# A change to a kernel

A Trainium2 kernel in Tile. Each change is traced through the code before it is run; then its result is given, and at the end why.

## The inputs

From the reference program:

~~~python
D_MODEL = 1024
BATCH = 1
SEQ = 256
DEPTH = 2
N_MIXERS = 2
N_RG_LAYERS = (DEPTH + 1) // 2
N_NSA_LAYERS = DEPTH // 2
RMS_EPS = 1e-6
D_FF = 4 * D_MODEL
D_RNN = D_MODEL
RG_BLOCKS = 4
RG_BLOCK_W = D_RNN // RG_BLOCKS
CONV_W = 4
RG_C = 8.0
N_HEADS = 16
HEAD_DIM = D_MODEL // N_HEADS
N_KV_GROUPS = 4
HEADS_PER_GROUP = N_HEADS // N_KV_GROUPS
CMP_LEN = 32
CMP_STRIDE = 16
CMP_RATIO = CMP_LEN // CMP_STRIDE
SLC_LEN = 64
N_SELECT = 16
WINDOW = 512
Q_BLOCK = 128
Q_COLS = N_HEADS * HEAD_DIM
KV_COLS = N_KV_GROUPS * HEAD_DIM
GATE_COLS = 3 * N_HEADS
NSA_IN_COLS = Q_COLS + 6 * KV_COLS + GATE_COLS
ALIBI_MAX = 8.0
NEG_INF = -1e30
FORCE_BONUS = 1e4
kernel_name = 'hybrid_rglru_nsa_trunk'
~~~

The reference program's inputs, by name, type and shape:

~~~text
x: float32 [1, 256, 1024]
norm_mix: float32 [2, 1024]
norm_ffn: float32 [2, 1024]
norm_final: float32 [1024]
rg_w_in: float32 [1, 1024, 2048]
rg_conv_w: float32 [1, 4, 1024]
rg_conv_b: float32 [1, 1024]
rg_w_a: float32 [1, 4, 256, 256]
rg_b_a: float32 [1, 1024]
rg_w_x: float32 [1, 4, 256, 256]
rg_b_x: float32 [1, 1024]
rg_lambda: float32 [1, 1024]
rg_w_out: float32 [1, 1024, 1024]
nsa_w_in: float32 [1, 1024, 2608]
nsa_b_gate: float32 [1, 48]
nsa_pe_k: float32 [1, 32, 64]
nsa_pe_v: float32 [1, 32, 64]
nsa_w1_k: float32 [1, 2048, 64]
nsa_w2_k: float32 [1, 64, 64]
nsa_w1_v: float32 [1, 2048, 64]
nsa_w2_v: float32 [1, 64, 64]
nsa_w_out: float32 [1, 1024, 1024]
mlp_w_up: float32 [2, 1024, 4096]
mlp_w_down: float32 [2, 4096, 1024]
~~~

## The kernel

This version passes the check below. Parts that the changes do not touch are left out, as marked.

~~~python
from contextlib import ExitStack
import numpy as np
import concourse.bass as bass
import concourse.tile as tile
from concourse import mybir
from concourse._compat import with_exitstack
F32 = mybir.dt.float32
F32R = mybir.dt.float32r
AF = mybir.ActivationFunctionType
OP = mybir.AluOpType
AX = mybir.AxisListType
PSUM = bass.MemoryType.PSUM
P = 128
S = 256
D = 1024
KC = D // P
NF = 32
NH = 16
NEG = -1e30
EPS = 1e-6
NVCOL = 560
NB = 15
NCP = 16
V_GM, V_GF, V_GL = 0, 16, 32
V_CW, V_CB, V_BA, V_BX, V_LAM = 40, 72, 80, 88, 96
V_PEK, V_PEV, V_BG = 104, 120, 136
V_N = 184
C_ID, C_D0, C_D1, C_DC, C_MC, C_BM, C_QS, C_SL = 0, 128, 256, 512, 544, 576, 584, 592
C_N = 608
# ... lines 30 to 46 left out
def mlp_pieces(i):
    return [("up%d" % i, m) for m in range(NF)] + [("dn%d" % i, m * 4 + j) for m in range(8) for j in range(4)]
def piece_cols(name):
    return 2 * NVCOL if name == "v" else 1024
@with_exitstack
def trunk_kernel(ctx: ExitStack, tc: tile.TileContext, x_in, vec_in, const_in, w2_in, wts, out):
# ... lines 53 to 55 left out
    consts = ctx.enter_context(tc.tile_pool(name="consts", bufs=1))
    xpool = ctx.enter_context(tc.tile_pool(name="xres", bufs=1))
    hpool = ctx.enter_context(tc.tile_pool(name="hsplit", bufs=1))
    raw = ctx.enter_context(tc.tile_pool(name="raw", bufs=5))
    wsp = ctx.enter_context(tc.tile_pool(name="wsplit", bufs=7))
    spool = ctx.enter_context(tc.tile_pool(name="stats", bufs=1))
# ... lines 62 to 65 left out
    WMAX = 2 * NVCOL
    def issue(parts=1):
        i = state["dma"]
        if i >= len(order):
            return
        n = piece_cols(order[i][0])
        t = raw.tile([P, WMAX], F32, name="raw", tag="raw")
        src = wts[offs[i]:offs[i + 1]].rearrange("(p n) -> p n", p=P)
        for a in range(0, n, n // parts):
            nc.sync.dma_start(t[:, a:a + n // parts], src[:, a:a + n // parts])
        raws[i] = t
        state["dma"] += 1
    def split_hi(eng=None):
# ... lines 79 to 84 left out
        hi = wsp.tile([P, WMAX], F32R, name="whi", tag="whi")
        lo = wsp.tile([P, WMAX], F32R, name="wlo", tag="wlo")
# ... lines 87 to 91 left out
        state["split"] += 1
    def split_lo(eng=None):
        i = state["lo"]
        if i >= state["split"]:
            return
        n = piece_cols(order[i][0])
        hi, lo = ready[i]
        (eng or dve).tensor_tensor(lo[:, :n], raws.pop(i)[:, :n], hi[:, :n].bitcast(F32), op=OP.subtract)
        state["lo"] += 1
    deferred = []
    def later(fn):
        deferred.append(fn)
    def flush():
        todo, deferred[:] = deferred[:], []
        for fn in todo:
            fn()
    def tick(lo=None, hi=None):
        split_lo(lo)
        flush()
        split_hi(hi)
    def get(name, idx):
        i = state["get"]
        assert order[i] == (name, idx), (order[i], name, idx)
        state["get"] += 1
        assert state["lo"] > i
        return ready.pop(i)
    def mm3(ps, wh, wl, xh, xl, start, stop):
        pe.matmul(ps, wh, xh, start=start, stop=False)
        pe.matmul(ps, wh, xl, start=False, stop=False)
        pe.matmul(ps, wl, xh, start=False, stop=stop)
    vec = consts.tile([P, V_N], F32, name="vec")
    xt = xpool.tile([P, KC, S], F32, name="xt")
    nc.scalar.dma_start(vec, vec_in)
    nc.sync.dma_start(xt[:, 0:2], x_in[:, 0:2])
    issue(2)
    for k in (2, 4, 6):
        nc.scalar.dma_start(xt[:, k:k + 2], x_in[:, k:k + 2])
    for _ in range(3):
        issue()
    cst = consts.tile([P, C_N], F32, name="cst")
    w2raw = consts.tile([64, 192], F32, name="w2raw")
    ones = consts.tile([P, P], F32, name="ones")
    pool.memset(ones, 1.0)
    epst = consts.tile([P, 1], F32, name="epst")
    pool.memset(epst, EPS)
    hh = hpool.tile([P, KC, S], F32R, name="hh")
    hl = hpool.tile([P, KC, S], F32R, name="hl")
    acc = spool.tile([P, S], F32, name="acc")
    rstd = spool.tile([P, S + 2], F32, name="rstd")
    def chunk_stats(m):
        if m == 0:
            pool.tensor_tensor(acc, xt[:, 0], xt[:, 0], op=OP.mult)
        else:
            sq = spool.tile([P, S], F32, name="sq", tag="sq", bufs=2)
            pool.tensor_tensor(sq, xt[:, m], xt[:, m], op=OP.mult)
            pool.tensor_tensor(acc, acc, sq, op=OP.add)
    def chunk_h(m, gcol):
        g = vec[:, gcol + m:gcol + m + 1]
        act.activation(hh[:, m], xt[:, m], AF.Identity, scale=g)
        dve.scalar_tensor_tensor(hl[:, m], xt[:, m], g, hh[:, m].bitcast(F32), op0=OP.mult, op1=OP.subtract)
    def stats_mm(ps, natural=False):
        pe.matmul(ps[:, :S], ones, acc, start=True, stop=True)
        if natural:
            for i in range(2):
                pe.matmul(ps[:, S + i:S + i + 1], acc[:, i * P:(i + 1) * P], ones[:, 0:1], start=True, stop=True)
    def stats_fin(ps, natural=False):
        n = S + 2 if natural else S
        act.activation(rstd[:, :n], ps[:, :n], AF.Sqrt, bias=epst, scale=1.0 / D)
        dve.reciprocal(rstd[:, :n], rstd[:, :n])
    rs = rstd[:, :S]
    def proj(z, name, idx, kk=None, after_first=None):
        wh, wl = get(name, idx)
        for k in range(KC):
            w = slice(k * P, (k + 1) * P)
            mm3(z, wh[:, w], wl[:, w], hh[:, k], hl[:, k], k == 0, k == KC - 1)
    def residual(z, m):
        dve.tensor_tensor(xt[:, m], xt[:, m], z, op=OP.add)
    def split_first():
        hi = wsp.tile([P, WMAX], F32R, name="whi", tag="whi")
        lo = wsp.tile([P, WMAX], F32R, name="wlo", tag="wlo")
        r = raws.pop(0)
        for a in (0, 512):
            w = slice(a, a + 512)
            dve.tensor_copy(hi[:, w], r[:, w])
            dve.tensor_tensor(lo[:, w], r[:, w], hi[:, w].bitcast(F32), op=OP.subtract)
            yield
        ready[0] = (hi, lo)
        state["split"] = state["lo"] = 1
    with tc.tile_pool(name="x2", bufs=1) as x2p:
        x2 = x2p.tile([P, KC, S], F32, name="x2")
# ... lines 182 to 200 left out
    with ExitStack() as ph:
        rg = ph.enter_context(tc.tile_pool(name="rg", bufs=1))
        tmp = ph.enter_context(tc.tile_pool(name="rgtmp", bufs=2))
        zps = ph.enter_context(tc.tile_pool(name="rgz", bufs=6, space=PSUM))
        sps = ph.enter_context(tc.tile_pool(name="rgs", bufs=1, space=PSUM))
        lam = vec[:, V_LAM:V_LAM + 8]
        sp = rg.tile([P, 8], F32, name="sp")
        nsp = rg.tile([P, 8], F32, name="nsp")
        e8 = rg.tile([P, 8], F32, name="e8")
        s8 = rg.tile([P, 8], F32, name="s8")
        s2 = rg.tile([P, 8], F32, name="s2")
        ac = rg.tile([P, 8], F32, name="ac")
        dve.scalar_tensor_tensor(e8, lam, -1.0, lam, op0=OP.mult, op1=OP.max)
        act.activation(e8, e8, AF.Exp, scale=-1.0)
        dve.tensor_scalar(s8, e8, 2.0, None, op0=OP.add)
        dve.reciprocal(s8, s8)
        dve.tensor_tensor(s8, s8, e8, op=OP.mult)
        dve.tensor_tensor(s2, s8, s8, op=OP.mult)
        NT = 9
        dve.tensor_scalar(ac, s2, 1.0 / (2 * NT + 1), 1.0 / (2 * NT - 1), op0=OP.mult, op1=OP.add)
        for j in range(NT - 2, -1, -1):
            dve.tensor_tensor(ac, ac, s2, op=OP.mult)
            dve.tensor_scalar(ac, ac, 1.0 / (2 * j + 1), None, op0=OP.add)
        dve.tensor_tensor(ac, ac, s8, op=OP.mult)
        dve.tensor_scalar(sp, lam, -1.0, 0.0, op0=OP.mult, op1=OP.max)
        dve.scalar_tensor_tensor(sp, ac, 2.0, sp, op0=OP.mult, op1=OP.add)
        dve.tensor_scalar(nsp, sp, -8.0, None, op0=OP.mult)
        dve.tensor_scalar(sp, sp, 8.0, None, op0=OP.mult)
        st = sps.tile([P, 512], F32, name="st", tag="st")
        r_t, i_t, t_t, a_t, y_t = ({} for _ in range(5))
        xb, xbh, xbl = {}, {}, {}
        def rtile(d, key, name, bufs=8, dt=F32):
            d[key] = rg.tile([P, S], dt, name=name, tag=name, bufs=bufs)
            return d[key]
        def xb_chunk(m):
            z = zps.tile([P, S], F32, name="z", tag="z")
            proj(z, "in", 8 + m)
            if m == 0:
                stats_mm(st)
                stats_fin(st)
            tick(pool if m in (1, 2, 4, 5, 7) else None)
            xp = tmp.tile([P, S + 3], F32, name="xp", tag="xp")
            pool.memset(xp[:, :3], 0.0)
            dve.tensor_tensor(xp[:, 3:], z, rs, op=OP.mult)
            c = rtile(xb, m, "xb", bufs=8)
            cw = lambda i: vec[:, V_CW + i * 8 + m:V_CW + i * 8 + m + 1]
            act.activation(c, xp[:, 3:], AF.Identity, bias=vec[:, V_CB + m:V_CB + m + 1], scale=cw(3))
            def conv():
                for i in range(3):
                    dve.scalar_tensor_tensor(c, xp[:, i:i + S], cw(i), c, op0=OP.mult, op1=OP.add)
                hi, lo = rtile(xbh, m, "xbh", dt=F32R), rtile(xbl, m, "xbl", dt=F32R)
                dve.tensor_copy(hi, c)
                dve.tensor_tensor(lo, c, hi.bitcast(F32), op=OP.subtract)
            later(conv)
        def gate_block(b):
            wh, wl = get("gate", b)
            for mo in range(2):
                m = 2 * b + mo
                for which in range(2):
                    z = zps.tile([P, S], F32, name="z", tag="z")
                    for k in range(2):
                        o = ((which * 2 + mo) * 2 + k) * P
                        mm3(z, wh[:, o:o + P], wl[:, o:o + P], xbh[2 * b + k], xbl[2 * b + k], k == 0, k == 1)
                    if which == 0:
                        act.activation(rtile(r_t, m, "r", bufs=8), z, AF.Sigmoid, bias=vec[:, V_BA + m:V_BA + m + 1])
                    else:
                        act.activation(rtile(i_t, m, "i"), z, AF.Sigmoid, bias=vec[:, V_BX + m:V_BX + m + 1])
                pool.tensor_tensor(i_t[m], i_t[m], xb[m], op=OP.mult)
                act.activation(rtile(t_t, m, "t"), r_t[m], AF.Tanh, scale=sp[:, m:m + 1])
            tick(pool)
        def lru_exp(ms):
            for m in ms:
                a_t[m] = r_t[m]
                act.activation(a_t[m], r_t[m], AF.Exp, scale=nsp[:, m:m + 1])
                a2 = tmp.tile([P, S], F32, name="a2", tag="a2")
                pool.tensor_tensor(a2, a_t[m], a_t[m], op=OP.mult)
                dve.scalar_tensor_tensor(t_t[m], a2, 1.0, t_t[m], op0=OP.add, op1=OP.mult)
        def lru_scan(ms):
            for m in ms:
                act.activation(t_t[m], t_t[m], AF.Sqrt)
                dve.tensor_tensor(i_t[m], i_t[m], t_t[m], op=OP.mult)
                dve.tensor_tensor_scan(t_t[m], a_t[m], i_t[m], 0.0, op0=OP.mult, op1=OP.add)
        def y_chunk(m, eng=None):
            z = zps.tile([P, S], F32, name="z", tag="z")
            proj(z, "in", m)
            tick(eng)
            dve.tensor_tensor(rtile(y_t, m, "y"), z, rs, op=OP.mult)
        ph_, pl_ = {}, {}
        def y_gelu(ms):
            for m in ms:
                act.activation(y_t[m], y_t[m], AF.Gelu_apprx_tanh)
                dve.tensor_tensor(y_t[m], y_t[m], t_t[m], op=OP.mult)
                hi, lo = rtile(ph_, m, "xbh", dt=F32R), rtile(pl_, m, "xbl", dt=F32R)
                dve.tensor_copy(hi, y_t[m])
                dve.tensor_tensor(lo, y_t[m], hi.bitcast(F32), op=OP.subtract)
        for m in range(8):
            xb_chunk(m)
        gate_block(0)
        gate_block(1)
        lru_exp(range(0, 4))
        y_chunk(0)
        lru_scan(range(0, 4))
        gate_block(2)
        gate_block(3)
        lru_exp(range(4, 8))
        y_chunk(1, pool)
        lru_scan(range(4, 8))
        y_chunk(2, pool)
        y_chunk(3)
        y_chunk(4, pool)
        y_gelu(range(0, 4))
        y_chunk(5)
# ... lines 313 to 316 left out
        for m in range(8):
            z = zps.tile([P, S], F32, name="z", tag="z")
            wh, wl = get("out", m)
            for k in range(KC):
                w = slice(k * P, (k + 1) * P)
                mm3(z, wh[:, w], wl[:, w], ph_[k], pl_[k], k == 0, k == KC - 1)
            tick()
            residual(z, m)
            chunk_h(m, V_GF)
            chunk_stats(m)
    def mlp(layer, epilogue):
        with ExitStack() as ph:
            up = ph.enter_context(tc.tile_pool(name="up%d" % layer, bufs=1))
            tmp = ph.enter_context(tc.tile_pool(name="mtmp%d" % layer, bufs=2))
            zps = ph.enter_context(tc.tile_pool(name="mz%d" % layer, bufs=6, space=PSUM))
            sps = ph.enter_context(tc.tile_pool(name="ms%d" % layer, bufs=1, space=PSUM))
            uh = [up.tile([P, S], F32R, name="uh", tag="uh", bufs=NF) for _ in range(NF)]
            ul = [up.tile([P, S], F32R, name="ul", tag="ul", bufs=NF) for _ in range(NF)]
            st = sps.tile([P, 512], F32, name="st", tag="st")
            for m in range(NF):
                z = zps.tile([P, S], F32, name="z", tag="z")
                proj(z, "up%d" % layer, m)
                if m == 0:
                    stats_mm(st)
                    stats_fin(st)
                tick()
                t = tmp.tile([P, S], F32, name="t", tag="t")
                dve.scalar_tensor_tensor(t, z, 0.0, rs, op0=OP.max, op1=OP.mult)
                u = tmp.tile([P, S], F32, name="u", tag="u")
                act.activation(u, t, AF.Square)
                act.activation(uh[m], t, AF.Square)
                later(lambda u=u, m=m: dve.tensor_tensor(ul[m], u, uh[m].bitcast(F32), op=OP.subtract))
            for m in range(8):
                z = zps.tile([P, S], F32, name="z", tag="z")
                for j in range(4):
                    wh, wl = get("dn%d" % layer, m * 4 + j)
                    for k in range(8):
                        w = slice(k * P, (k + 1) * P)
                        mm3(z, wh[:, w], wl[:, w], uh[j * 8 + k], ul[j * 8 + k],
                            j == 0 and k == 0, j == 3 and k == 7)
                    tick()
                residual(z, m)
                epilogue(m)
    def to_mix(m):
        chunk_h(m, V_GM + 8)
        chunk_stats(m)
    mlp(0, to_mix)
    with ExitStack() as ph:
        at = ph.enter_context(tc.tile_pool(name="at", bufs=1))
        fps = ph.enter_context(tc.tile_pool(name="fz", bufs=2, space=PSUM))
        kh = at.tile([P, 4, 2 * S + NCP], F32R, name="kh")
        kl = at.tile([P, 4, 2 * S + NCP], F32R, name="kl")
        pool.memset(kl.bitcast(F32), 0.0)
        vh = at.tile([P, 2, 2, S], F32R, name="vh")
        vl = at.tile([P, 2, 2, S], F32R, name="vl")
        gts = at.tile([P, 2, NH, 3], F32, name="gts")
        bdh = [at.tile([P, 512], F32R, name="bdh%d" % p) for p in range(2)]
        bdl = [at.tile([P, 512], F32R, name="bdl%d" % p) for p in range(2)]
        identf = cst[:, C_ID:C_ID + P]
        idr = at.tile([P, P], F32R, name="idr")
        dmr = at.tile([P, P + S], F32R, name="dmr")
# ... lines 378 to 381 left out
        def qchunk(c, z):
            t = at.tile([P, S], F32, name="qt", tag="t", bufs=2)
            dve.scalar_tensor_tensor(t, z, cst[:, C_QS + c:C_QS + c + 1], rs, op0=OP.mult, op1=OP.mult)
            a = sa[c] = at.tile([P, S], F32R, name="sa", tag="sa", bufs=6)
            b = sb[c] = at.tile([P, S], F32R, name="sb", tag="sb", bufs=6)
            act.copy(a[:64], t[:64])
            act.copy(b[64:], t[64:])
            def lo():
                dve.tensor_tensor(a[64:], t[:64], a[:64].bitcast(F32), op=OP.subtract)
                dve.tensor_tensor(b[:64], t[64:], b[64:].bitcast(F32), op=OP.subtract)
            later(lo)
        def kchunk(gp, br, z):
            t = at.tile([P, S], F32, name="kt", tag="t", bufs=2)
            dve.tensor_tensor(t, z, rs, op=OP.mult)
            cs = slice(br * S, (br + 1) * S)
            for hf in range(2):
                own, oth = slice(hf * 64, hf * 64 + 64), slice(64 - hf * 64, 128 - hf * 64)
                g = gp * 2 + hf
                act.copy(kh[own, g, cs], t[own])
                act.copy(kh[oth, g, cs], t[own])
                def lo(own=own, g=g):
                    dve.tensor_tensor(kl[own, g, cs], t[own], kh[own, g, cs].bitcast(F32), op=OP.subtract)
                later(lo)
        with ExitStack() as pre:
            ct = pre.enter_context(tc.tile_pool(name="ct", bufs=1))
            pps = pre.enter_context(tc.tile_pool(name="pre_ps", bufs=1, space=PSUM))
            st = pps.tile([P, 512], F32, name="st", tag="m", bufs=2)
            ZW = 62
            def compress_z(zf, gp, z):
                for hf in range(2):
                    g = gp * 2 + hf
                    own = slice(hf * 64, hf * 64 + 64)
                    dst = zf[:, g * NB:(g + 1) * NB].rearrange("p n l -> p (n l)")
                    dve.tensor_tensor(dst[:64], z[own, :240], rs[own, :240], op=OP.mult)
                    dve.tensor_tensor(dst[64:], z[own, 16:], rs[own, 16:], op=OP.mult)
            def compress_split(which, zf):
                pecol = V_PEK if which == 0 else V_PEV
                pool.tensor_copy(zf[:, 60], vec[:, pecol:pecol + 16])
                pool.memset(zf[:, 61], 0.0)
                zh = ct.tile([P, ZW, 16], F32R, name="zh", tag="zh%d" % which)
                zl = ct.tile([P, ZW, 16], F32R, name="zl", tag="zl%d" % which)
                act.copy(zh, zf)
                dve.tensor_tensor(zl, zf, zh.bitcast(F32), op=OP.subtract)
                return zh, zl
            def compress_mm(which, zh, zl):
                wh, wl = get("w1k" if which == 0 else "w1v", 0)
                hp = pps.tile([64, 512], F32, name="hp", tag="m", bufs=2)
                for l in range(16):
                    w = slice(l * 64, (l + 1) * 64)
                    mm3(hp[:, :ZW], wh[:, w], wl[:, w], zh[:, :, l], zl[:, :, l], l == 0, l == 15)
                tick()
                cb = ct.tile([64, 2], F32, name="cb", tag="cb%d" % which)
                dve.tensor_copy(cb, hp[:, 60:62])
                hid = ct.tile([64, 4, NCP], F32, name="hid", tag="hid%d" % which)
                pool.memset(hid, 0.0)
                act.activation(hid[:, :, :NB], hp[:, :60].rearrange("p (g n) -> p g n", g=4),
                               AF.Gelu_apprx_tanh, bias=cb[:, 0:1])
                return hid
            w2h = ct.tile([64, 192], F32R, name="w2h")
            w2l = ct.tile([64, 192], F32R, name="w2l")
            act.copy(w2h, w2raw)
            dve.tensor_tensor(w2l, w2raw, w2h.bitcast(F32), op=OP.subtract)
            def kc_out(hid):
                h_h = ct.tile([64, 4 * NCP], F32R, name="hkh")
                h_l = ct.tile([64, 4 * NCP], F32R, name="hkl")
# ... lines 447 to 449 left out
                o = pps.tile([P, 4 * NCP], F32, name="kco", tag="m", bufs=2)
# ... lines 451 to 453 left out
                for hf in range(2):
                    own = slice(hf * 64, hf * 64 + 64)
                    dve.tensor_tensor(kl[own, hf::2, 2 * S:], o4[own, hf::2],
                                      kh[own, hf::2, 2 * S:].bitcast(F32), op=OP.subtract)
            def vc_out(hid):
                rep = ct.tile([64, 4, 4, NCP], F32R, name="hvh")
                repl = ct.tile([64, 4, 4, NCP], F32R, name="hvl")
                hb = hid[:, :, None, :].to_broadcast([64, 4, 4, NCP])
                for g in range(4):
                    hb = hid[:, g, None, :].to_broadcast([64, 4, NCP])
                    act.copy(rep[:, g], hb)
                    dve.tensor_tensor(repl[:, g], hb, rep[:, g].bitcast(F32), op=OP.subtract)
                for p in range(2):
                    lh = rep[:, 2 * p:2 * p + 2].rearrange("p g c n -> p (g c n)")
                    ll = repl[:, 2 * p:2 * p + 2].rearrange("p g c n -> p (g c n)")
                    o = pps.tile([P, 64], F32, name="vco", tag="m", bufs=2)
                    mm3(o, lh, ll, w2h[:, P:], w2l[:, P:], True, True)
                    bd = ct.tile([P, 8, 64], F32, name="bd", tag="bd")
                    dve.tensor_tensor(bd, o[:, None, :].to_broadcast([P, 8, 64]),
                                      cst[:, C_BM:C_BM + 8, None].to_broadcast([P, 8, 64]), op=OP.mult)
                    bf = bd.rearrange("p j e -> p (j e)")
                    act.copy(bdh[p], bf)
                    dve.tensor_tensor(bdl[p], bf, bdh[p].bitcast(F32), op=OP.subtract)
            zks = []
            for i, nm in enumerate(("ck", "cv")):
                zf = ct.tile([P, ZW, 16], F32, name="zf", tag="zf")
                for gp in range(2):
                    z = fps.tile([P, S], F32, name="z", tag="z")
                    proj(z, nm, gp)
                    if i == 0 and gp == 0:
                        stats_mm(st, True)
                        stats_fin(st, True)
                    tick()
                    compress_z(zf, gp, z)
                zks.append(compress_split(i, zf))
            zk, zv = zks
            for br, nm in enumerate(("ks", "kw")):
                z = fps.tile([P, S], F32, name="z", tag="z")
                proj(z, nm, 0)
                tick()
                kchunk(0, br, z)
            vz = [[pps.tile([P, 512], F32, name="vz", tag="vz%d%d" % (h, b)) for b in range(2)] for h in range(2)]
            for i in range(4):
                wh, wl = get("v", i)
                for kk in range(2):
                    k = 2 * i + kk
                    for h in range(2):
                        ts_ = slice(h * P, (h + 1) * P)
                        for b, (c0, n) in enumerate(((0, S + 48), (S + 48, S))):
                            ws = slice(kk * NVCOL + c0, kk * NVCOL + c0 + n)
                            ps = vz[h][b][:, :n]
                            pe.matmul(ps, hh[:, k, ts_], wh[:, ws], start=(k == 0), stop=False)
                            pe.matmul(ps, hh[:, k, ts_], wl[:, ws], start=False, stop=False)
                            pe.matmul(ps, hl[:, k, ts_], wh[:, ws], start=False, stop=(k == KC - 1))
                tick()
            for h in range(2):
                rc = rstd[:, S + h:S + h + 1]
                dve.scalar_tensor_tensor(gts[:, h].rearrange("p a b -> p (a b)"), vz[h][0][:, S:S + 48], rc,
                                         vec[:, V_BG:V_BG + 48], op0=OP.mult, op1=OP.add)
                for b in range(2):
                    act.activation(vh[:, h, b], vz[h][b][:, :S], AF.Identity, scale=rc)
                    dve.scalar_tensor_tensor(vl[:, h, b], vz[h][b][:, :S], rc, vh[:, h, b].bitcast(F32),
                                             op0=OP.mult, op1=OP.subtract)
            gflat = gts.rearrange("p h a b -> p (h a b)")
            hid_k = compress_mm(0, *zk)
            for c in range(4):
                z = fps.tile([P, S], F32, name="z", tag="z")
                proj(z, "q", c)
                tick()
                qchunk(c, z)
                if c == 0:
# ... lines 525 to 530 left out
        at2 = ph.enter_context(tc.tile_pool(name="at2", bufs=1))
        s0p = ph.enter_context(tc.tile_pool(name="s0p", bufs=1, space=PSUM))
        s1p = ph.enter_context(tc.tile_pool(name="s1p", bufs=1, space=PSUM))
        app = ph.enter_context(tc.tile_pool(name="app", bufs=1, space=PSUM))
        oh = [at2.tile([P, S], F32R, name="oh", tag="oh", bufs=8) for _ in range(8)]
        ol = [at2.tile([P, S], F32R, name="ol", tag="ol", bufs=8) for _ in range(8)]
# ... lines 537 to 539 left out
        def cmp_softmax(p):
            sc = app.tile([P, 8, 2, NCP], F32, name="sc", tag="ct")
            for c in range(4):
                for hf in range(2):
                    x = (sb if hf else sa)[4 * p + c]
                    g = 2 * p + hf
                    for qc in range(2):
                        o = sc[:, hf * 4 + c, qc]
                        qs = slice(qc * P, (qc + 1) * P)
                        pe.matmul(o, x[:, qs], kh[:, g, 2 * S:], start=True, stop=False)
                        pe.matmul(o, x[:, qs], kl[:, g, 2 * S:], start=False, stop=True)
            s = at2.tile([P, 8, 2, NCP], F32, name="cs", tag="cs", bufs=1)
            dc = cst[:, None, C_DC:C_DC + 32].to_broadcast([P, 8, 32])
            mc = cst[:, None, C_MC:C_MC + 32].to_broadcast([P, 8, 32])
            sl = cst[:, C_SL + 8 * p:C_SL + 8 * p + 8, None].to_broadcast([P, 8, 32])
            f3 = lambda t: t.rearrange("p j q n -> p j (q n)")
            f2 = lambda t: t.rearrange("p j q n -> p (j q) n")
            dve.tensor_tensor(f3(s), f3(sc), dc, op=OP.add)
            mx = at2.tile([P, 16], F32, name="cmx", tag="cmx", bufs=1)
            dve.tensor_reduce(mx, f2(s), axis=AX.X, op=OP.max)
            dve.tensor_tensor(f2(s), f2(s), mx[:, :, None].to_broadcast([P, 16, NCP]), op=OP.subtract)
            dve.tensor_tensor(f3(s), f3(s), sl, op=OP.mult)
            act.activation(f3(s), f3(s), AF.Exp)
            dve.tensor_tensor(f3(s), f3(s), mc, op=OP.mult)
            dve.tensor_reduce(mx, f2(s), axis=AX.X, op=OP.add)
            dve.tensor_scalar(mx, mx, 1e-30, None, op0=OP.max)
            dve.reciprocal(mx, mx)
            for g in range(2):
                h0 = (2 * p + g) * 4
                dve.tensor_tensor(mx[:, g * 8:(g + 1) * 8].rearrange("p (c q) -> p c q", c=4),
                                  mx[:, g * 8:(g + 1) * 8].rearrange("p (c q) -> p c q", c=4),
                                  gts[:, :, h0:h0 + 4, 0].rearrange("p q c -> p c q"), op=OP.mult)
            sq_ = at2.tile([P, 2, 8, NCP], F32, name="cs2", tag="cs2", bufs=1)
            for qc in range(2):
                dve.tensor_tensor(sq_[:, qc], s[:, :, qc],
                                  mx.rearrange("p (j q) -> p j q", q=2)[:, :, qc, None].to_broadcast([P, 8, NCP]),
                                  op=OP.mult)
            return sq_
        def cmp_transpose(p, sq_):
            ct_ = app.tile([P, S], F32, name="ctp", tag="ct")
            for qc in range(2):
                pe.transpose(ct_[:, qc * P:(qc + 1) * P], sq_[:, qc].rearrange("p j n -> p (j n)"), identf)
            pch[p] = at2.tile([P, S], F32R, name="pch", tag="pch", bufs=2)
            pcl[p] = at2.tile([P, S], F32R, name="pcl", tag="pcl", bufs=2)
            act.copy(pch[p], ct_)
            dve.tensor_tensor(pcl[p], ct_, pch[p].bitcast(F32), op=OP.subtract)
        def scores(s):
            p, c, hf = heads[s]
            g = 2 * p + hf
            h = g * 4 + c
            slope = float(2.0 ** (-8.0 * (h + 1) / 16))
            x = (sb if hf else sa)[4 * p + c]
            mx = at2.tile([P, 8], F32, name="mx", tag="mx", bufs=2)
            sm = at2.tile([P, 8], F32, name="sm", tag="sm", bufs=3)
            pt = at2.tile([P, 6 * P], F32, name="pt", tag="pt", bufs=3)
            pt_[s] = (pt, sm, h)
            for qc in range(2):
                nk = (qc + 1) * P
                sp_ = (s1p if qc else s0p).tile([P, 2, nk], F32, name="s%d" % qc, tag="s")
                qs = slice(qc * P, (qc + 1) * P)
                krow = lambda t, r: t[r, g, :2 * S].rearrange("p (b k) -> p b k", b=2)[:, :, :nk]
                dm = dmr[:, qc * P:qc * P + nk]
                pe.matmul(sp_, x[:, qs], krow(kh, slice(0, P)), start=True, stop=False)
                pe.matmul(sp_, x[:, qs], krow(kl, slice(0, P)), start=False, stop=False)
                pe.matmul(sp_, idr, dm[:, None, :].to_broadcast([P, 2, nk]), start=False, stop=True)
                mq = mx[:, 2 * qc:2 * qc + 2]
                dve.tensor_reduce(mq, sp_, axis=AX.X, op=OP.max)
                dve.tensor_scalar(mq, mq, -slope, None, op0=OP.mult)
                for b in range(2):
                    o = (qc * 2 * P) + b * nk
                    act.activation(pt[:, o:o + nk], sp_[:, b], AF.Exp, bias=mx[:, 2 * qc + b:2 * qc + b + 1],
                                   scale=slope, accum_out=sm[:, 2 * qc + b:2 * qc + b + 1])
        def rescale(s):
            pt, sm, h = pt_[s]
            dve.tensor_scalar(sm[:, :4], sm[:, :4], 1e-30, None, op0=OP.max)
            dve.reciprocal(sm[:, :4], sm[:, :4])
            s2_ = sm[:, :4].rearrange("p (q b) -> p q b", q=2)
            dve.tensor_tensor(s2_, s2_, gts[:, :, h, 1:3], op=OP.mult)
            for qc in range(2):
                nk = (qc + 1) * P
                v = pt[:, qc * 2 * P:qc * 2 * P + 2 * nk].rearrange("p (b k) -> p b k", b=2)
                pool.tensor_tensor(v, v, sm[:, 2 * qc:2 * qc + 2, None].to_broadcast([P, 2, nk]), op=OP.mult)
        def transposes(s):
            pt, _, _ = pt_.pop(s)
            pth_[s], ptl_[s] = [], []
            for b in range(2):
                tp = app.tile([P, 3 * P], F32, name="tp", tag="tp%d" % b)
                for i, o in enumerate((b * P, 2 * P + b * S, 2 * P + b * S + P)):
                    pe.transpose(tp[:, i * P:(i + 1) * P], pt[:, o:o + P], identf)
                hi = at2.tile([P, 3 * P], F32R, name="pth", tag="pth", bufs=4)
                lo = at2.tile([P, 3 * P], F32R, name="ptl", tag="ptl", bufs=4)
                act.copy(hi, tp)
                dve.tensor_tensor(lo, tp, hi.bitcast(F32), op=OP.subtract)
                pth_[s].append(hi)
                ptl_[s].append(lo)
        def pv(s):
            p, c, hf = heads[s]
            g = 2 * p + hf
            j = hf * 4 + c
            cc = 4 * p + c
            o = app.tile([64, S], F32, name="o", tag="o")
            b64 = slice(j * 64, (j + 1) * 64)
            mm3(o, bdh[p][:, b64], bdl[p][:, b64], pch[p], pcl[p], True, False)
            gs = slice(g * 64, (g + 1) * 64)
            for b in range(2):
                hi, lo = pth_[s][b], ptl_[s][b]
                mm3(o, vh[:, 0, b, gs], vl[:, 0, b, gs], hi[:, :S], lo[:, :S], False, False)
                mm3(o[:, P:], vh[:, 1, b, gs], vl[:, 1, b, gs], hi[:, S:], lo[:, S:], False, b == 1)
            own = slice(hf * 64, hf * 64 + 64)
            act.copy(oh[cc][own], o)
            dve.tensor_tensor(ol[cc][own], o, oh[cc][own].bitcast(F32), op=OP.subtract)
        fillers = []
        def add_proj(name, idx, done):
            box = {}
            def part(i):
                def run():
                    if i == 0:
                        box["w"] = get(name, idx)
                        box["z"] = fps.tile([P, S], F32, name="z", tag="z")
                    wh, wl = box["w"]
                    for k in (2 * i, 2 * i + 1):
                        w = slice(k * P, (k + 1) * P)
                        mm3(box["z"], wh[:, w], wl[:, w], hh[:, k], hl[:, k], k == 0, k == KC - 1)
                    if i == 3:
                        tick()
                        done(box["z"])
                return run
            fillers.extend(part(i) for i in range(4))
        for br, nm in enumerate(("ks", "kw")):
            add_proj(nm, 1, lambda z, br=br: kchunk(1, br, z))
        for c in range(4, 8):
            add_proj("q", c, lambda z, c=c: qchunk(c, z))
        obox = {}
        def out_part(half, m, done):
            def part(i):
                def run():
                    key = (half, m // 2)
                    if key not in obox:
                        obox[key] = get("o%d" % half, m // 2)
                    if i == 0:
                        obox["z"] = fps.tile([P, S], F32, name="z", tag="z")
                    wh, wl = obox[key]
                    for kk in (2 * i, 2 * i + 1):
                        o = (m % 2) * 512 + kk * P
                        k = half * 4 + kk
                        mm3(obox["z"], wh[:, o:o + P], wl[:, o:o + P], oh[k], ol[k], kk == 0, kk == 3)
                    if i == 1:
                        if m % 2:
                            tick()
                        done(obox["z"])
                return run
            return [part(0), part(1)]
        late = []
        for m in range(8):
            late += out_part(0, m, lambda z, m=m: residual(z, m))
        def fill(n):
            for _ in range(n):
                if fillers:
                    fillers.pop(0)()
        sqs = {}
        quota = {**{s: 3 for s in range(8)}, **{s: 2 for s in range(11, 19)}}
        for s in range(19):
            if s < 16:
                scores(s)
            if s in (0, 8):
                flush()
                sqs[s // 8] = cmp_softmax(s // 8)
            if s == 11:
                fillers += late
            nf = quota.get(s, 0)
            fill((nf + 1) // 2)
            if 1 <= s <= 16:
                rescale(s - 1)
            if 2 <= s <= 17:
                transposes(s - 2)
            if s in (2, 10):
                cmp_transpose(s // 8, sqs[s // 8])
            fill(nf // 2)
            if s >= 3:
                pv(s - 3)
        fill(99)
        for m in range(8):
            for f in out_part(1, m, lambda z, m=m: residual(z, m)):
                f()
            chunk_h(m, V_GF + 8)
            chunk_stats(m)
    fin = ctx.enter_context(tc.tile_pool(name="fin", bufs=1))
    xg = fin.tile([P, KC, S], F32, name="xg")
    sq7 = fin.tile([P, S], F32, name="sq7")
    def to_final(m):
        if m < KC - 1:
            chunk_stats(m)
        else:
            dve.tensor_tensor(sq7, xt[:, m], xt[:, m], op=OP.mult)
        act.activation(xg[:, m], xt[:, m], AF.Identity, scale=vec[:, V_GL + m:V_GL + m + 1])
    mlp(1, to_final)
    fp = ctx.enter_context(tc.tile_pool(name="finps", bufs=1, space=PSUM))
    st = fp.tile([P, 512], F32, name="st")
    pe.matmul(st[:, :S], ones, acc, start=True, stop=False)
    pe.matmul(st[:, :S], ones, sq7, start=False, stop=True)
    stats_fin(st)
    rb = rs[:, None, :]
    for eng, q, a, n in ((dve, nc.sync, 0, 3), (pool, nc.scalar, 6, 2), (dve, nc.sync, 3, 3)):
        eng.tensor_tensor(xg[:, a:a + n], xg[:, a:a + n], rb.to_broadcast([P, n, S]), op=OP.mult)
        q.dma_start(out[:, a:a + n], xg[:, a:a + n])
def _chunk(w, m):
    return w[:, m * P:(m + 1) * P].reshape(-1, P, P).transpose(1, 0, 2).reshape(P, -1)
def _arrange(inp):
    f = {k: np.asarray(v) for k, v in inp.items()}
    x = f["x"][0]
    xT = np.ascontiguousarray(x.reshape(S, KC, P).transpose(2, 1, 0))
    cols = lambda v: v.reshape(-1, P).T
    dup = lambda a: np.concatenate([a, a], axis=0)
    pe2 = lambda a: np.concatenate([a[:16].T, a[16:].T], axis=0)
    vec = np.concatenate([
        cols(f["norm_mix"][0]), cols(f["norm_mix"][1]), cols(f["norm_ffn"][0]), cols(f["norm_ffn"][1]),
        cols(f["norm_final"]),
# ... lines 757 to 796 left out
        half = int(name[1])
# ... lines 798 to 808 left out
    for qc in range(2):
# ... lines 810 to 824 left out
def kernel(**inputs):
# ... lines 826 to 829 left out
    for i, a in enumerate(_arrange(inputs)):
        arrays["in_%d_dram" % i] = a
        args.append(nc.dram_tensor("in_%d_dram" % i, a.shape, mybir.dt.from_np(a.dtype), kind="ExternalInput").ap())
    args.append(nc.dram_tensor("out_0_dram", (P, KC, S), F32, kind="ExternalOutput").ap())
# ... lines 834 to 839 left out
~~~

## The check

Each version is built for the chip and then run in the instruction-level simulator with its race detector on. The run must end, and the outputs must be finite and agree with the reference within bounds. A version can fail by a data race, a semaphore race, a deadlock, NaN or inf, wrong values, a read of memory that it has not written, or a refusal by the build. The simulator fills memory that was never written with NaN and refuses most reads of bytes that still belong to an earlier tile. Tile gives a tile its slot at its first write; tiles of one tag take their slots in the order in which the code first writes them, while other ready work may be reordered; a deadlock over slots is found when the kernel is built.

## Change 1, to the kernel above

~~~diff
--- before.py
+++ after.py
@@ -138,22 +138,30 @@
     hl = hpool.tile([P, KC, S], F32R, name="hl")
     acc = spool.tile([P, S], F32, name="acc")
     rstd = spool.tile([P, S + 2], F32, name="rstd")
-    def chunk_stats(m):
-        if m == 0:
-            pool.tensor_tensor(acc, xt[:, 0], xt[:, 0], op=OP.mult)
+    sqs = [spool.tile([P, S], F32, name="sq%d" % i) for i in range(2)]
+    def chunk_stats(m, eng="pool"):
+        dst = acc if m == 0 else sqs[m % 2]
+        if m == KC - 1:
+            dve.tensor_tensor(dst, xt[:, m], xt[:, m], op=OP.mult)
+            return
+        if eng == "act":
+            act.activation(dst, xt[:, m], AF.Square)
         else:
-            sq = spool.tile([P, S], F32, name="sq", tag="sq", bufs=2)
-            pool.tensor_tensor(sq, xt[:, m], xt[:, m], op=OP.mult)
-            pool.tensor_tensor(acc, acc, sq, op=OP.add)
+            pool.tensor_tensor(dst, xt[:, m], xt[:, m], op=OP.mult)
+        if m:
+            pool.tensor_tensor(acc, acc, dst, op=OP.add)
     def chunk_h(m, gcol):
         g = vec[:, gcol + m:gcol + m + 1]
         act.activation(hh[:, m], xt[:, m], AF.Identity, scale=g)
         dve.scalar_tensor_tensor(hl[:, m], xt[:, m], g, hh[:, m].bitcast(F32), op0=OP.mult, op1=OP.subtract)
-    def stats_mm(ps, natural=False):
-        pe.matmul(ps[:, :S], ones, acc, start=True, stop=True)
-        if natural:
-            for i in range(2):
-                pe.matmul(ps[:, S + i:S + i + 1], acc[:, i * P:(i + 1) * P], ones[:, 0:1], start=True, stop=True)
+    def stats_mm(ps, natural=False, parts=2):
+        srcs = (acc, sqs[1])[:parts]
+        for j, t in enumerate(srcs):
+            pe.matmul(ps[:, :S], ones, t, start=(j == 0), stop=(j == parts - 1))
+        for i in range(2 if natural else 0):
+            for j, t in enumerate(srcs):
+                pe.matmul(ps[:, S + i:S + i + 1], t[:, i * P:(i + 1) * P], ones[:, 0:1],
+                          start=(j == 0), stop=(j == parts - 1))
     def stats_fin(ps, natural=False):
         n = S + 2 if natural else S
         act.activation(rstd[:, :n], ps[:, :n], AF.Sqrt, bias=epst, scale=1.0 / D)
@@ -232,26 +240,33 @@
         def rtile(d, key, name, bufs=8, dt=F32):
             d[key] = rg.tile([P, S], dt, name=name, tag=name, bufs=bufs)
             return d[key]
-        def xb_chunk(m):
+        def xb_mm(m):
             z = zps.tile([P, S], F32, name="z", tag="z")
             proj(z, "in", 8 + m)
-            if m == 0:
-                stats_mm(st)
-                stats_fin(st)
-            tick(pool if m in (1, 2, 4, 5, 7) else None)
-            xp = tmp.tile([P, S + 3], F32, name="xp", tag="xp")
-            pool.memset(xp[:, :3], 0.0)
-            dve.tensor_tensor(xp[:, 3:], z, rs, op=OP.mult)
-            c = rtile(xb, m, "xb", bufs=8)
-            cw = lambda i: vec[:, V_CW + i * 8 + m:V_CW + i * 8 + m + 1]
-            act.activation(c, xp[:, 3:], AF.Identity, bias=vec[:, V_CB + m:V_CB + m + 1], scale=cw(3))
-            def conv():
-                for i in range(3):
-                    dve.scalar_tensor_tensor(c, xp[:, i:i + S], cw(i), c, op0=OP.mult, op1=OP.add)
-                hi, lo = rtile(xbh, m, "xbh", dt=F32R), rtile(xbl, m, "xbl", dt=F32R)
-                dve.tensor_copy(hi, c)
-                dve.tensor_tensor(lo, c, hi.bitcast(F32), op=OP.subtract)
-            later(conv)
+            return z
+        cw = lambda i, m: vec[:, V_CW + i * 8 + m:V_CW + i * 8 + m + 1]
+        xps = {}
+        def tap(m, i):
+            dve.scalar_tensor_tensor(xb[m], xps[m][:, i:i + S], cw(i, m), xb[m], op0=OP.mult, op1=OP.add)
+        def xb_step(m, z, lo=None):
+            if m - 1 in xb:
+                tap(m - 1, 0)
+            if m - 2 in xb:
+                dve.tensor_copy(rtile(xbh, m - 2, "xbh", dt=F32R), xb[m - 2])
+            if m - 1 in xb:
+                tap(m - 1, 1)
+            if m < 8:
+                xps[m] = xp = tmp.tile([P, S + 3], F32, name="xp", tag="xp", bufs=3)
+                pool.memset(xp[:, :3], 0.0)
+                dve.tensor_tensor(xp[:, 3:], z, rs, op=OP.mult)
+            if m - 1 in xb:
+                tap(m - 1, 2)
+            if m - 2 in xb:
+                dve.tensor_tensor(rtile(xbl, m - 2, "xbl", dt=F32R), xb[m - 2], xbh[m - 2].bitcast(F32),
+                                  op=OP.subtract)
+            if m < 8:
+                act.activation(rtile(xb, m, "xb"), xps[m][:, 3:], AF.Identity,
+                               bias=vec[:, V_CB + m:V_CB + m + 1], scale=cw(3, m))
         def gate_block(b):
             wh, wl = get("gate", b)
             for mo in range(2):
@@ -267,19 +282,28 @@
                         act.activation(rtile(i_t, m, "i"), z, AF.Sigmoid, bias=vec[:, V_BX + m:V_BX + m + 1])
                 pool.tensor_tensor(i_t[m], i_t[m], xb[m], op=OP.mult)
                 act.activation(rtile(t_t, m, "t"), r_t[m], AF.Tanh, scale=sp[:, m:m + 1])
-            tick(pool)
+            tick(None, dve)
         def lru_exp(ms):
+            a2s = []
             for m in ms:
                 a_t[m] = r_t[m]
                 act.activation(a_t[m], r_t[m], AF.Exp, scale=nsp[:, m:m + 1])
-                a2 = tmp.tile([P, S], F32, name="a2", tag="a2")
-                pool.tensor_tensor(a2, a_t[m], a_t[m], op=OP.mult)
-                dve.scalar_tensor_tensor(t_t[m], a2, 1.0, t_t[m], op0=OP.add, op1=OP.mult)
+                a2 = tmp.tile([P, S], F32, name="a2", tag="a2", bufs=2)
+                a2s.append((m, a2))
+                dve.tensor_tensor(a2, a_t[m], a_t[m], op=OP.mult)
+                if len(a2s) == 2:
+                    for mm, aa in a2s:
+                        dve.scalar_tensor_tensor(t_t[mm], aa, 1.0, t_t[mm], op0=OP.add, op1=OP.mult)
+                    a2s = []
         def lru_scan(ms):
+            ms = list(ms)
             for m in ms:
                 act.activation(t_t[m], t_t[m], AF.Sqrt)
-                dve.tensor_tensor(i_t[m], i_t[m], t_t[m], op=OP.mult)
-                dve.tensor_tensor_scan(t_t[m], a_t[m], i_t[m], 0.0, op0=OP.mult, op1=OP.add)
+            for a in range(0, len(ms), 2):
+                for m in ms[a:a + 2]:
+                    dve.tensor_tensor(i_t[m], i_t[m], t_t[m], op=OP.mult)
+                for m in ms[a:a + 2]:
+                    dve.tensor_tensor_scan(t_t[m], a_t[m], i_t[m], 0.0, op0=OP.mult, op1=OP.add)
         def y_chunk(m, eng=None):
             z = zps.tile([P, S], F32, name="z", tag="z")
             proj(z, "in", m)
@@ -287,15 +311,32 @@
             dve.tensor_tensor(rtile(y_t, m, "y"), z, rs, op=OP.mult)
         ph_, pl_ = {}, {}
         def y_gelu(ms):
+            ms = list(ms)
             for m in ms:
                 act.activation(y_t[m], y_t[m], AF.Gelu_apprx_tanh)
-                dve.tensor_tensor(y_t[m], y_t[m], t_t[m], op=OP.mult)
-                hi, lo = rtile(ph_, m, "xbh", dt=F32R), rtile(pl_, m, "xbl", dt=F32R)
-                dve.tensor_copy(hi, y_t[m])
-                dve.tensor_tensor(lo, y_t[m], hi.bitcast(F32), op=OP.subtract)
-        for m in range(8):
-            xb_chunk(m)
+            for a in range(0, len(ms), 2):
+                pr = ms[a:a + 2]
+                for m in pr:
+                    dve.tensor_tensor(y_t[m], y_t[m], t_t[m], op=OP.mult)
+                for m in pr:
+                    dve.tensor_copy(rtile(ph_, m, "xbh", dt=F32R), y_t[m])
+                for m in pr:
+                    dve.tensor_tensor(rtile(pl_, m, "xbl", dt=F32R), y_t[m], ph_[m].bitcast(F32), op=OP.subtract)
+        zq = []
+        for m in range(3):
+            zq.append(xb_mm(m))
+            tick(pool if m else None)
+        stats_mm(st, parts=1)
+        stats_fin(st)
+        for m in range(3):
+            xb_step(m, zq[m])
+        for m in range(3, 8):
+            z = xb_mm(m)
+            tick(pool if m != 5 else None)
+            xb_step(m, z)
         gate_block(0)
+        xb_step(8, None)
+        xb_step(9, None)
         gate_block(1)
         lru_exp(range(0, 4))
         y_chunk(0)
@@ -478,19 +519,19 @@
             for i, nm in enumerate(("ck", "cv")):
                 zf = ct.tile([P, ZW, 16], F32, name="zf", tag="zf")
                 for gp in range(2):
-                    z = fps.tile([P, S], F32, name="z", tag="z")
+                    z = pps.tile([P, 512], F32, name="cz", tag="vz%d%d" % (i, gp))[:, :S]
                     proj(z, nm, gp)
                     if i == 0 and gp == 0:
                         stats_mm(st, True)
                         stats_fin(st, True)
-                    tick()
+                    tick(pool)
                     compress_z(zf, gp, z)
                 zks.append(compress_split(i, zf))
             zk, zv = zks
             for br, nm in enumerate(("ks", "kw")):
-                z = fps.tile([P, S], F32, name="z", tag="z")
+                z = fps.tile([P, 512], F32, name="z", tag="z")[:, :S]
                 proj(z, nm, 0)
-                tick()
+                tick(pool)
                 kchunk(0, br, z)
             vz = [[pps.tile([P, 512], F32, name="vz", tag="vz%d%d" % (h, b)) for b in range(2)] for h in range(2)]
             for i in range(4):
@@ -517,7 +558,7 @@
             gflat = gts.rearrange("p h a b -> p (h a b)")
             hid_k = compress_mm(0, *zk)
             for c in range(4):
-                z = fps.tile([P, S], F32, name="z", tag="z")
+                z = fps.tile([P, 512], F32, name="z", tag="z")[:, :S]
                 proj(z, "q", c)
                 tick()
                 qchunk(c, z)
@@ -595,7 +636,8 @@
             pt_[s] = (pt, sm, h)
             for qc in range(2):
                 nk = (qc + 1) * P
-                sp_ = (s1p if qc else s0p).tile([P, 2, nk], F32, name="s%d" % qc, tag="s")
+                sp_ = (s1p if qc else s0p).tile([P, 512], F32, name="s%d" % qc, tag="s")
+                sp_ = sp_[:, :2 * nk].rearrange("p (b k) -> p b k", b=2)
                 qs = slice(qc * P, (qc + 1) * P)
                 krow = lambda t, r: t[r, g, :2 * S].rearrange("p (b k) -> p b k", b=2)[:, :, :nk]
                 dm = dmr[:, qc * P:qc * P + nk]
@@ -655,13 +697,13 @@
                 def run():
                     if i == 0:
                         box["w"] = get(name, idx)
-                        box["z"] = fps.tile([P, S], F32, name="z", tag="z")
+                        box["z"] = fps.tile([P, 512], F32, name="z", tag="z")[:, :S]
                     wh, wl = box["w"]
                     for k in (2 * i, 2 * i + 1):
                         w = slice(k * P, (k + 1) * P)
                         mm3(box["z"], wh[:, w], wl[:, w], hh[:, k], hl[:, k], k == 0, k == KC - 1)
                     if i == 3:
-                        tick()
+                        tick(pool)
                         done(box["z"])
                 return run
             fillers.extend(part(i) for i in range(4))
@@ -677,7 +719,8 @@
                     if key not in obox:
                         obox[key] = get("o%d" % half, m // 2)
                     if i == 0:
-                        obox["z"] = fps.tile([P, S], F32, name="z", tag="z")
+                        zp, zt = ((fps, "z"), (fps, "z"), (s0p, "s"), (s1p, "s"))[m % 4 if half else 0]
+                        obox["z"] = zp.tile([P, 512], F32, name="oz", tag=zt)[:, :S]
                     wh, wl = obox[key]
                     for kk in (2 * i, 2 * i + 1):
                         o = (m % 2) * 512 + kk * P
@@ -685,7 +728,7 @@
                         mm3(obox["z"], wh[:, o:o + P], wl[:, o:o + P], oh[k], ol[k], kk == 0, kk == 3)
                     if i == 1:
                         if m % 2:
-                            tick()
+                            tick(pool if half == 0 or m % 4 == 1 else None)
                         done(obox["z"])
                 return run
             return [part(0), part(1)]
@@ -696,14 +739,13 @@
             for _ in range(n):
                 if fillers:
                     fillers.pop(0)()
-        sqs = {}
+        csm = {}
         quota = {**{s: 3 for s in range(8)}, **{s: 2 for s in range(11, 19)}}
         for s in range(19):
             if s < 16:
                 scores(s)
-            if s in (0, 8):
-                flush()
-                sqs[s // 8] = cmp_softmax(s // 8)
+            if s in (1, 9):
+                csm[s // 8] = cmp_softmax(s // 8)
             if s == 11:
                 fillers += late
             nf = quota.get(s, 0)
@@ -712,8 +754,8 @@
                 rescale(s - 1)
             if 2 <= s <= 17:
                 transposes(s - 2)
-            if s in (2, 10):
-                cmp_transpose(s // 8, sqs[s // 8])
+            if s in (3, 11):
+                cmp_transpose(s // 8, csm[s // 8])
             fill(nf // 2)
             if s >= 3:
                 pv(s - 3)
@@ -722,21 +764,16 @@
             for f in out_part(1, m, lambda z, m=m: residual(z, m)):
                 f()
             chunk_h(m, V_GF + 8)
-            chunk_stats(m)
+            chunk_stats(m, "act")
     fin = ctx.enter_context(tc.tile_pool(name="fin", bufs=1))
     xg = fin.tile([P, KC, S], F32, name="xg")
-    sq7 = fin.tile([P, S], F32, name="sq7")
     def to_final(m):
-        if m < KC - 1:
-            chunk_stats(m)
-        else:
-            dve.tensor_tensor(sq7, xt[:, m], xt[:, m], op=OP.mult)
+        chunk_stats(m)
         act.activation(xg[:, m], xt[:, m], AF.Identity, scale=vec[:, V_GL + m:V_GL + m + 1])
     mlp(1, to_final)
     fp = ctx.enter_context(tc.tile_pool(name="finps", bufs=1, space=PSUM))
     st = fp.tile([P, 512], F32, name="st")
-    pe.matmul(st[:, :S], ones, acc, start=True, stop=False)
-    pe.matmul(st[:, :S], ones, sq7, start=False, stop=True)
+    stats_mm(st)
     stats_fin(st)
     rb = rs[:, None, :]
     for eng, q, a, n in ((dve, nc.sync, 0, 3), (pool, nc.scalar, 6, 2), (dve, nc.sync, 3, 3)):
~~~

### Trace

**Step 1. Hunks in order.**
- `sqs` (two [P, S] F32 tiles, tags `sq0`/`sq1`) replaces the rotating `sq`; `chunk_stats` takes `eng`, and chunk 7 goes by `dve` into `sqs[1]`.
- `stats_mm` takes `parts` and sums `acc` and `sqs[1]` in PSUM.
- `xb_chunk` becomes `xb_mm` plus a skewed `xb_step`; `xp` has bufs=3; the deferred `conv` is gone.
- `gate_block` ticks with `(None, dve)`; `lru_exp`, `lru_scan`, `y_gelu` work in pairs.
- Driver loop: three projections, then stats, then steps 0 to 9.
- `ck`/`cv` outputs go to `pps` tags `vz00..vz11`; other `z` and score tiles become [P, 512] with slices.
- `tick(pool)` in several places; `out_part(1, ..)` rotates over `fps`, `s0p`, `s1p`.
- Attention loop: `sqs` becomes `csm`; `cmp_softmax` moves from s = 0, 8 to s = 1, 9 and its `flush()` is removed; `cmp_transpose` moves to 3, 11.
- Tail: `chunk_stats(m, "act")`, `sq7` removed, final `stats_mm(st)`.

**Step 2. chunk_stats.** m=0 writes `acc`. m=1 writes `sqs[1]`, then `acc += sqs[1]`. m=2 uses `sqs[0]`; m=5 is the last added use of `sqs[1]`. m=7 gives 7 % 2 = 1, so `dve` overwrites `sqs[1]` after the pool add of m=5, which Tile orders by tracking the tile. `acc` then holds chunks 0 to 6 and `sqs[1]` holds chunk 7. Every chunk is counted once.

**Step 3. stats_mm.** Does a start flag in the same bank spoil an earlier group? Columns 0..255 take two matmuls, start then stop. Only then does column 256 take its pair, then column 257. The Trainium skill's PSUM page says `first_mm` clears bits over the whole bank but not data, so a group already closed keeps its sums. No two groups are open together. The first call uses `parts=1`, when `sqs[1]` is unwritten, and reads only `acc`. How `acc` is first filled lies in lines left out (182 to 200). The three later calls come after a full run m=0..7: the output loop of the first mixer, `to_mix`, and the output loop of attention; the last call follows `to_final`. All find `sqs[1]` written.

**Step 4. xb_step by hand.** Step 0: xb and xbh are empty, so it writes `xps[0]` and `xb[0]`. Step 1: taps 0, 1, 2 on `xb[0]` from `xps[0]`, and `xb[1]` written. Step 2: tap(1,0), hi of chunk 0, whose three taps were done in step 1, then lo of chunk 0. Step 7: taps on 6, hi/lo of 5. Step 8: taps on 7, hi/lo of 6, no new chunk. Step 9: `8 in xb` is false; hi/lo of 7. `xps[3]` takes the slot of `xps[0]`, last read in step 1. `gate_block(0)` needs chunks 0 and 1, `gate_block(1)` 2 and 3; both are ready. `gate_block(3)` needs 6 and 7, made by steps 8 and 9 before it.

**Step 5. Ticks and slots there.** Eight ticks before, 3 + 5 = 8 now, so the `assert state["lo"] > i` sees the same counts. Three live `z` tiles fit the six buffers. The a2 pairs: two writes, two reads, then the third a2 reuses the first slot; no cycle. `split_hi(dve)` runs partly left-out lines, not judged here.

**Step 6. PSUM in attention.** `fps` 2 + tag `m` 2 + four `vz` = 8 banks, unchanged. `cz` in tag `vz00` is read by `compress_z` before `vz[0][0]` is first written, and all four go likewise. The score slices are [:, :256] and [:, :512], one bank each. `oz` in `s0p`/`s1p` appears after s=15, when the last scores have been read. Pool ticks run on SBUF operands only, which GpSimd may access.

**Step 7. The removed flush, s = 9.** `qchunk` writes `a[:64]` and `b[64:]` at once; `a[64:]` and `b[:64]` are written only by `lo()`, which `later(lo)` defers. In `add_proj`, part 3 runs `tick()` and then `done(...)`, so each chunk's `lo` waits for the following tick. Fillers: 6 projections × 4 parts = 24; quota 3 for s = 0..7 gives 24. The final part, at the end of s=7, is `qchunk(7)`, leaving its `lo` in `deferred`. What flushes it before `cmp_softmax(1)`? The quota has no entry for 8, 9 or 10, so `fill` gets 0; `late` joins at s=11; `scores`, `rescale`, `transposes` and `pv` contain no tick. The old `flush()` at s=8 closed this, and it is gone.

**Step 8. What is read.** At s=9 `cmp_softmax(1)` loops c=0..3 with `x = (sb if hf else sa)[4 * p + c]`; c=3 gives `sa[7]` and `sb[7]`. `pe.matmul(o, x[:, qs], kh[:, g, 2 * S:], ...)` takes all 128 partitions. Half of each tile has not been written by then in traced order; the later `lo` is recorded as a write after this read, so tracking will not move it in front. With bufs=6, `sa[7]` is the eighth tile and reuses the slot of `sa[1]`; its partitions 64..127 still hold the earlier tile's bytes.

**Step 9. The same at s = 1.** `qchunk(3)` ends the pre phase with its `lo` deferred. s=0 runs only parts 0, 1, 2 of `ks`, none of which ticks. At s=1 `cmp_softmax(0)` comes before `fill(2)`, so part 3's tick is too late. It reads `sa[3][64:]` and `sb[3][:64]`. Lines 525 to 530 and 537 to 539 are left out and could hold a tick; if they hold none, this is the first failure. The s=9 case depends on printed lines only.

**Step 10. Tail.** The Square on ScalarE for m=0..6 reads `xt` and writes F32 tiles, legal; the pool adds follow by tracking. `sq7` has no remaining printed reader, and `csm` replaces every printed `sqs` use in the loop.

**Step 11. Weighing.** The statistics, conv skew and bank reuse hold up. The missing flush makes a matmul read halves of the query tiles that their tile has not written, certain at s=9 and probable at s=1. The simulator is expected to refuse that read as another tile's or unwritten bytes, before any wrong or NaN output is compared.

Verdict before the run: it reads memory that it has not written, or goes out of bounds (chance of passing: 4 in 100).

### Result

The version read memory that it had not written, or went out of bounds.

~~~text
RuntimeError: Attempt to read data for sbuf tensor sa_4389 (id: 622) accessed memory that's potentially conflicting with
  - ul_1469 (line 375, id: 269)
  - ul_1470 (line 375, id: 270)
~~~

## Trying a fix

Step 9 found this. The refused `sa_4389` (id 622) conflicts with `ul_1469` and `ul_1470` (ids 269, 270; line 375 is theirs), not with `sa[1]`. It is thus likely first-round `sa[3]` at s = 1, before the repeat of steps 7 and 8. Both need the `flush()` back.

~~~diff
--- before.py
+++ after.py
@@ -745,4 +745,6 @@
             if s < 16:
                 scores(s)
+            if s in (0, 8):
+                flush()
             if s in (1, 9):
                 csm[s // 8] = cmp_softmax(s // 8)
~~~

The deferred halves of `sa[3]`, `sb[3]`, `sa[7]` and `sb[7]` are again written at s = 0 and s = 8, before `cmp_softmax` reads them at s = 1 and s = 9. No filler defers another query chunk in between. The patch adds no tile, and the softmax stays at its later place. The remaining risk is a second fault behind the first, in left-out lines such as `split_hi` with `dve` or the first filling of `acc`; that seems small. Chance of passing: 90 in 100.

The patched version passed the check.

The run confirms that the missing flush was what the check refused, and that no second fault stops the check; the patched version was not run on a chip. The patch cures the fault. It restores the two flushes that the change removed and keeps the later `cmp_softmax` and `cmp_transpose`. That the refused tile was `sa[3]` stays an inference, marked likely, since left-out lines could tick. The s=8 flush was not tested apart from the s=0 one, and no further place to mend shows.

## Why change 1 failed

The rule is the check's own: most reads of bytes that still belong to an earlier tile are refused, this one among them. Tile orders conflicting accesses as they are traced, so a write traced after the matmul to bytes that it reads is never moved ahead of it. Before the change, the `flush()` at s=0 and s=8 emitted every queued `lo` just ahead of `cmp_softmax`. By the code a chip would be harmed too (not run): stale bytes would enter the compressed scores.

The trace in hindsight. The forecast was right. Steps 7 to 9 decided it, and they hold.

Recounted: 6 projections of 4 parts make 24, and 8 trips of 3 use them all by s=7; index 7 modulo 6 is slot 1.

Step 9 rested on left-out lines and left s=1 as probable. The owners named in the message reduce that doubt: likely s=1 came first, and s=9 was never reached. The second site, `sa[7]` and `sb[7]` at s=9, is absent from the patched version, which flushes at s=8. Step 3's remark that `sqs[1]` is unwritten at the `parts=1` call rests on left-out lines too, and nothing hangs on it.

To carry over. When a change moves a consumer of deferred writes or drops a `flush()` of them, list what is queued at each read of their tiles and find the tick or flush that emits it first, counting filler parts trip by trip, including the trips whose quota is zero.
